# A change to a kernel

A Trainium2 kernel in Tile for eight cores. Each change is traced through the code before it is run; then its result is given, and at the end why.

## The inputs

From the reference program:

~~~python
D_MODEL = 1024
BATCH = 1
SEQ = 512
DEPTH = 1
PLE_DIM = 256
D_MIX = D_MODEL
CONV_WIDTH = D_MIX // 2
CONV_HEADS = 8
POOL_WIDTH = D_MIX - CONV_WIDTH
POOL_WINDOWS = (2, 4, 8, 16)
POOL_GROUP = POOL_WIDTH // len(POOL_WINDOWS)
IN_PROJ_WIDTH = 3 * CONV_WIDTH + POOL_WIDTH
CONV_K = 3
PEER_HEADS = 8
PEER_QDIM = 256
PEER_HALF = PEER_QDIM // 2
N_KEYS = 128
N_EXPERTS = N_KEYS * N_KEYS
PEER_TOPK = 16
TOKEN_BLOCK = 128
EPS = 1e-6
kernel_name = "hybrid_conv_pool_peer_block"
_drawn_inputs = setup_float32
def setup_float32(seed: int = 0) -> dict:
    key = jax.random.key(0)
    ks = jax.random.split(key, 20)
    f32 = jnp.float32
    def nrm(k, shape, scale):
        return jax.random.normal(k, shape, f32) * scale
    def gain(k, shape):
        return 1.0 + 0.05 * jax.random.normal(k, shape, f32)
    return {
        "x": nrm(ks[0], (BATCH, SEQ, D_MODEL), 1.0),
        "p": nrm(ks[1], (DEPTH, BATCH, SEQ, PLE_DIM), 1.0),
        "g_mix": gain(ks[2], (DEPTH, D_MODEL)),
        "w_in": nrm(ks[3], (DEPTH, D_MODEL, IN_PROJ_WIDTH), D_MODEL ** -0.5),
        "conv_w": nrm(ks[4], (DEPTH, CONV_K, CONV_WIDTH), CONV_K ** -0.5),
        "pool_w": nrm(ks[5], (DEPTH, len(POOL_WINDOWS), POOL_GROUP, POOL_GROUP), POOL_GROUP ** -0.5),
        "pool_scale": gain(ks[6], (DEPTH, POOL_WIDTH)),
        "w_o": nrm(ks[7], (DEPTH, D_MIX, D_MODEL), D_MIX ** -0.5),
        "g_ffn": gain(ks[8], (DEPTH, D_MODEL)),
        "w_q": nrm(ks[9], (DEPTH, D_MODEL, PEER_HEADS * PEER_QDIM), D_MODEL ** -0.5),
        "sub_keys": nrm(ks[10], (DEPTH, PEER_HEADS, 2, N_KEYS, PEER_HALF), PEER_HALF ** -0.5),
        "expert_u": nrm(ks[11], (DEPTH, N_EXPERTS, D_MODEL), D_MODEL ** -0.5),
        "expert_v": nrm(ks[12], (DEPTH, N_EXPERTS, D_MODEL), PEER_HEADS ** -0.5),
        "g_ple": gain(ks[13], (DEPTH, D_MODEL)),
        "w_ple_gate": nrm(ks[14], (DEPTH, D_MODEL, D_MODEL), D_MODEL ** -0.5),
        "w_ple_proj": nrm(ks[15], (DEPTH, PLE_DIM, D_MODEL), PLE_DIM ** -0.5),
        "g_final": gain(ks[16], (D_MODEL,)),
    }
def setup_float32(seed=0):
    import zlib
    import numpy as np
    out = dict(_drawn_inputs(seed))
    spreads = {}
    factors = {'g_ple': 7.703}
    for name, (base, spread) in spreads.items():
        noise = np.random.default_rng([zlib.crc32(name.encode()), seed]).standard_normal(out[name].shape)
        drawn = base * np.exp(spread * noise) if base else spread * noise
        out[name] = __import__('jax').numpy.asarray(drawn.astype(out[name].dtype))
    for name, factor in factors.items():
        out[name] = (out[name] * factor).astype(out[name].dtype)
    return out
def setup_inputs():
    return {k: jnp.asarray(v).astype(jnp.bfloat16) for k, v in setup_float32(0).items()}
~~~

## The kernel

This version passes the check below. Parts that the changes do not touch are left out, as marked.

~~~python
import numpy as np
import ml_dtypes
import concourse.bass as bass
import concourse.tile as tile
from concourse import mybir
ALU = mybir.AluOpType
ACTF = mybir.ActivationFunctionType
BF = mybir.dt.bfloat16
F32 = mybir.dt.float32
I32 = mybir.dt.int32
G8 = [list(range(8))]
EPS = 1e-6
SEGS = ((0, 1, 16), (1, 1, 8), (2, 2, 5), (4, 4, 3), (8, 8, 1))
NU1 = 7
NC_ = sum(na * nb for _, na, nb in SEGS)
def input_shard_spec():
    ax = ("core_a", "core_b", "hbm")
    return {
        "p": (None, None, ax, None),
# ... lines 20 to 27 stand in the diff
    out = np.zeros((8, 128, 5, 128), np.float32)
    for g in range(4):
        hw = 1 << g
        lo = np.clip(t - hw, 0, 512)
        hi = np.clip(t + hw, 0, 512)
        m = ((t[:, None] >= lo[None]) & (t[:, None] < hi[None])) / (hi - lo)[None] - np.eye(512)
        blk = lambda i, j: m[128 * i:128 * i + 128, 128 * j:128 * j + 128]
        tab = np.stack([blk(0, 0), blk(1, 1), blk(3, 3), blk(0, 1), blk(2, 1)], 1)
        out[2 * g:2 * g + 2] = tab[None]
    return out.astype(ml_dtypes.bfloat16).reshape(8, 128, 640)
def kernel(tc, ins, outs):
    nc = tc.nc
    out = outs[0]
    pid = nc.sync.partition_id()
# ... lines 42 to 50 left out
            for q in range(16):
                selT[r * 16 + q, c, 16 * c + q] = 1
    sel_d = nc.inline_tensor(selT.astype(ml_dtypes.bfloat16).reshape(128, 256), name="sel_tab")
    from contextlib import ExitStack
    es = ExitStack()
# ... lines 56 to 62 stand in the diff
            return psM.tile(list(shape), F32, name="mm", tag="mm")
        def big(shape=(128, 512), dt=F32):
            return psB.tile(list(shape), dt, name="big", tag="big")
        def tr(shape):
            return psT.tile(list(shape), BF, name="tr", tag="tr")
        dma = nc.sync.dma_start
        ust = es.enter_context(tc.sbuf_pool(name="ust", bufs=7))
        early = tc.sbuf_pool(name="early", bufs=1)
# ... lines 71 to 74 left out
        def pdma(lag=4, eng=None, **kw):
            d = (eng or nc.sync).dma_start(**kw)
            if gate_dma[0] is not None:
                after(d, gate_dma[0])
            if len(paced) >= lag:
                tc.add_manual_dep(d.ins, paced[-lag].ins.name, DEP, reason="pacing")
            paced.append(d)
            return d
        def fill(n, prev=None):
            w = big()
            for _ in range(n):
                m = nc.tensor.matmul(w[:], lhsT=warm[:, 0:128], rhs=warm[:], start=True, stop=True)
                if prev is not None:
                    after(m, prev)
            return m
        def after(a, b):
            tc.add_manual_dep(a.ins, b.ins.name, DEP, reason="order")
        ident = per.tile([128, 128], BF, name="ident")
        dma(out=ident[:], in_=ident_d[:, :])
# ... lines 94 to 97 left out
        dma(out=rows[0:8, :], in_=ins["g_mix"][0].rearrange("(k d) -> k d", d=128))
        dma(out=rows[8:12, :], in_=ins["pool_scale"][0].rearrange("(k d) -> k d", d=128))
        dma(out=rows[12:15, 0:64], in_=ins["conv_w"][0])
        x_sb = ea.tile([128, 4, 1024], BF, name="x_sb", tag="x8")
        xv = ins["x"][0].rearrange("(b p) d -> p b d", p=128)
        w_in = ea.tile([128, 8, 4, 64], BF, name="w_in")
        wiv = ins["w_in"][0].rearrange("(k d) (s c) -> d k s c", d=128, s=4)
        for j in range(4):
            (nc.scalar.dma_start if j % 2 == 0 else dma)(out=x_sb[:, j, :], in_=xv[:, j, :])
        for j, s in ((0, 1), (1, 0), (3, 3), (2, 2)):
            dma(out=w_in[:, :, j, :], in_=wiv[:, :, s, bass.ds(pid * 64, 64)])
        band = ea.tile([128, 5, 128], BF, name="band")
        pdma(out=band[:].rearrange("p a b -> p (a b)"), in_=band_d[bass.ds(pid, 1), :, :].rearrange("o p f -> (o p) f"))
        pwh = ea.tile([128, 8, 128], BF, name="pwh")
        pdma(out=pwh[64:128, :, :], in_=ins["pool_w"][0].rearrange("g (r c) d -> c (g r) d", c=64))
        x_own = per.tile([128, 512], BF, name="x_own")
        for hf in range(2):
            pdma(out=x_own[64 * hf:64 * hf + 64, :], in_=ins["x"][0][bass.ds(pid * 64, 64), 512 * hf:512 * hf + 512])
        woc = ea.tile([128, 4, 1024], BF, name="woc")
        wocv = ins["w_o"][0][0:512].rearrange("(r g p) n -> g r p n", r=8, p=16)
        for g in range(4):
            pdma(out=woc[:, g, :], in_=wocv[g])
        wop = ea.tile([128, 4, 1024], BF, name="wop")
        wov = ins["w_o"][0][512:1024].rearrange("(g d) n -> d g n", d=128)
        for g in range(0, 4, 2):
            pdma(out=wop[:, g:g + 2, :], in_=wov[:, g:g + 2, :])
        pair_s = per.tile([128, 128], F32, name="pair_s")
# ... lines 125 to 136 stand in the diff
        nc.gpsimd.iota(iok_s[:], pattern=[[1, 128]], base=0, channel_multiplier=0)
        iox_s = per.tile([128, 128, 16], BF, name="iox_s")
        nc.gpsimd.iota(iox_s[:], pattern=[[1, 128], [0, 16]], base=0, channel_multiplier=0, allow_small_or_imprecise_dtypes=True)
        identf = per.tile([128, 128], F32, name="identf")
        nc.gpsimd.tensor_copy(identf[:], ident[:])
# ... lines 142 to 147 left out
        def rpow(dst, ssq, n, eps=EPS):
            ms = per.tile([128, n], F32, name="ms", tag=f"ms{n}")
            nc.vector.tensor_scalar(out=ms[:], in0=ssq, scalar1=eps, scalar2=None, op0=ALU.add)
            nc.gpsimd.tensor_tensor(out=dst, in0=ms[:], in1=mhalf[:, 0:n], op=ALU.pow)
        fill(7)
        cols_ps = tr((128, 16))
        nc.tensor.transpose(cols_ps[:], rows[:], ident[0:16, 0:16])
# ... lines 155 to 159 left out
        row_ps = mm()
        for b in range(4):
            t = big((128, 8, 128), BF)
            for k in range(8):
                xm = nc.tensor.transpose(t[:, k, :], x_sb[:, b, 128 * k:128 * k + 128], ident[:])
            if b < 3:
                fill(3, xm)
# ... lines 167 to 170 left out
            nc.scalar.activation(out=sq[:], in_=x_sb[:, b, :], func=ACTF.Square, scale=1.0 / 32, accum_out=ssq[:, b:b + 1])
        for b in (0, 1, 3, 2):
            wv = w_in[:, :, b, :]
            (nc.gpsimd if b % 2 else nc.vector).tensor_tensor(out=wv, in0=wv, in1=cols[:, 0:8].unsqueeze(2).to_broadcast([128, 8, 64]), op=ALU.mult)
        rpow(rstd[:], ssq[:], 4)
        cb_ps = mm()
# ... lines 177 to 191 left out
        row = ea.tile([128, 512], F32, name="row")
# ... lines 193 to 212 left out
        after(nc.vector.tensor_tensor(out=b_sb[:], in0=row[64:128, :], in1=cb_ps[64:128, :], op=ALU.mult), usm)
# ... lines 214 to 236 left out
        pdma(lag=99, out=pair_s[:], in_=pair_d[:, :])
# ... lines 238 to 244 left out
        xom = nc.tensor.matmul(h_ps[:], lhsT=ident[:], rhs=x_own[:], start=True, stop=False, skip_group_check=True)
        after(xom, gate_dma[0])
        fr[0] = xom
        fchain(fill(3, xom))
        yTo = ea.tile([128, 8, 64], BF, name="yTo")
        yTc = ea.tile([128, 4, 64], BF, name="yTc")
        with tc.collective(replica_groups=G8, shared_outs=[yTo[64:128], yTc[:]], sems=2) as cc:
            inc = cc.remote_dma_broadcast_einops(yTc[:], yT[0:64, :], remote_sem=cc.sems[1], rearrange="R (g p) (S t) -> S (R p) g t", sizes={"p": 16})
            inc2 = cc.remote_dma_broadcast_einops(yTo[64:128], yT[64:128, :], remote_sem=cc.sems[0], rearrange="R p (S t) -> S p R t")
            cc.wait_inc(cc.sems[1], inc, acquire=[yTc[:]])
            cc.wait_inc(cc.sems[0], inc2, acquire=[yTo[64:128]])
        py_ps = big((128, 4, 64))
        def conv_mm(rs):
            for r in rs:
                for hf in range(2):
                    fchain(nc.tensor.matmul(h_ps[64 * hf:64 * hf + 64, :], lhsT=yTc[:, r, :], rhs=woc[:, r, 512 * hf:512 * hf + 512],
                                            start=False, stop=False, skip_group_check=True))
        conv_mm((0, 1))
        for g in range(4):
            for rr in range(2):
                fchain(nc.tensor.matmul(py_ps[:, g, :], lhsT=pwh[64:128, 2 * g + rr, :], rhs=yTo[64:128, 2 * g + rr, :], start=(rr == 0), stop=(rr == 1)))
        conv_mm((2, 3))
        yP = ea.tile([128, 4, 64], BF, name="yP")
        nc.vector.tensor_tensor(out=yP[:], in0=py_ps[:], in1=cols[:, 8:12].unsqueeze(2).to_broadcast([128, 4, 64]), op=ALU.mult)
        for g in range(4):
            for hf in range(2):
                hm = nc.tensor.matmul(h_ps[64 * hf:64 * hf + 64, :], lhsT=yP[:, g, :], rhs=wop[:, g, 512 * hf:512 * hf + 512],
                                 start=False, stop=(g == 3), skip_group_check=True)
        def row_rstd(src, nm, mat=pair_s, tie=lambda m: None, half=False, ps=None):
            s1 = per.tile([128, 1], F32, name="s1" + nm)
            sq = per.tile([128, 512], BF, name="sq2", tag="sq2")
            nc.scalar.activation(out=sq[:, 0:src.shape[-1]], in_=src, func=ACTF.Square, scale=(2.0 if half else 1.0) / 32, accum_out=s1[:])
            sp = ps() if ps else psT.tile([128, 1], F32, name="sp", tag="tr")
            m = nc.tensor.matmul(sp[:, 0:1], lhsT=mat[:], rhs=s1[:], start=True, stop=True)
            tie(m)
            r = per.tile([128, 1], F32, name="r" + nm)
            rpow(r[:], sp[:, 0:1], 1, EPS * (4 if half else 1))
            return r, m
        r2, spm = row_rstd(h_ps[:], "ffn")
        hg = per.tile([128, 512], F32, name="hg")
# ... lines 285 to 294 stand in the diff
        for c in range(2):
            xm = nc.tensor.transpose(t[:, c, :], xn2[:].bitcast(F32)[:, 128 * c:128 * c + 128], identf[:])
        xn2T = per.tile([128, 2, 2, 64], F32, name="xn2T")
        nc.vector.tensor_copy(xn2T[:].rearrange("p h c t -> p c h t"), t[:].rearrange("p c (h t) -> p c h t", h=2))
        X2 = [per.tile([128, 8, 128], BF, name=f"X2{n}") for n in range(4)]
        with tc.collective(replica_groups=G8, shared_outs=[x[:] for x in X2], sems=4) as cc:
            xb = xn2T[:].rearrange("p h c t -> p (h c t)").bitcast(BF)
            for n in range(4):
# ... lines 303 to 313 stand in the diff
            if pe_last[0] is not None:
                after(m, pe_last[0])
            pe_last[0] = m
        act_last = [None]
        def achain(m):
            if act_last[0] is not None:
# ... lines 320 to 326 stand in the diff
                    chain(m)
# ... lines 328 to 336 stand in the diff
        def h_block(i, mid=None):
            hp = mm()
# ... lines 339 to 348 stand in the diff
        t = tr((128, 2, 128))
        qT = per.tile([128, 2, 512], BF, name="qT")
        qm0 = None
        q_ps = [mm(), big()]
        for kh in range(4):
            for p in range(2):
                for k in range(2 * kh, 2 * kh + 2):
                    m = qm = nc.tensor.matmul(q_ps[p][:].rearrange("p (r t) -> p r t", r=8), lhsT=wq[:, k // 2, k % 2, 128 * p:128 * p + 128],
                                     rhs=xk(k), start=(k == 0), stop=(k == 7))
                    chain(m)
                    qm0 = qm if k == 0 and p == 0 else qm0
                    if qm0 is qm:
                        after(qm, um)
        gate_dma[0] = qm0
        pdma(lag=99, out=sk[:], in_=ins["sub_keys"][0, 0].rearrange("p n c -> n p c"))
# ... lines 364 to 382 stand in the diff
        gfinB = per.tile([128, 256], BF, name="gfinB")
# ... lines 384 to 390 stand in the diff
                m = nc.tensor.matmul(s_ps[:, b, :], lhsT=qT[:, p, 128 * b:128 * b + 128], rhs=skT[:, p, :], start=True, stop=True)
                chain(m)
            nc.vector.scalar_tensor_tensor(out=sp[:, p, :, :].bitcast(I32), in0=s_ps[:].bitcast(I32), scalar=-128,
                                           in1=iok_s[:].unsqueeze(1).to_broadcast([128, 4, 128]), op0=ALU.bitwise_and, op1=ALU.bitwise_or)
        qT_ev = []
        for p in range(2):
            qT_ev.append(nc.scalar.activation(out=qT[:, p, :].rearrange("c (b S q) -> c S b q", S=8, b=4), in_=q_ps[p][:].rearrange("c (S b q) -> c S b q", S=8, b=4), func=ACTF.Copy))
# ... lines 398 to 406 left out
        for p in range(2):
            for b in range(4):
                m = 2 * b + p
                nc.vector.max(out=v16[:, m, 0:8], in_=sp[:, p, b, :])
                nc.vector.match_replace(out=sp[:, p, b, :], in_to_replace=v16[:, m, 0:8], in_values=sp[:, p, b, :], imm_value=-3.0e38)
                nc.vector.max(out=v16[:, m, 8:16], in_=sp[:, p, b, :])
        v4 = v16[:].rearrange("a (b p) k -> a b p k", p=2)
        code = per.tile([128, 2, 4, 16], I32, name="code")
        vi = v16[:].bitcast(I32).rearrange("a (b p) k -> a b p k", p=2)
# ... lines 416 to 418 left out
        cd = per.tile([128, 4, NC_], I32, name="cd")
        o = 0
        for a0, na, nb in SEGS:
            def bc(x0, x1):
                return (x0[:, :, a0:a0 + na].unsqueeze(3).to_broadcast([128, 4, na, nb]),
                        x1[:, :, 0:nb].unsqueeze(2).to_broadcast([128, 4, na, nb]))
            i0, i1 = bc(v4[:, :, 0, :], v4[:, :, 1, :])
            nc.vector.tensor_tensor(out=cs[:, :, o:o + na * nb].rearrange("p b (x y) -> p b x y", x=na), in0=i0, in1=i1, op=ALU.add)
            i0, i1 = bc(code[:, 0, :, :], code[:, 1, :, :])
            nc.vector.tensor_tensor(out=cd[:, :, o:o + na * nb].rearrange("p b (x y) -> p b x y", x=na), in0=i0, in1=i1, op=ALU.bitwise_or)
            o += na * nb
        cmx = per.tile([128, 4], F32, name="cmx")
        mx = nc.vector.tensor_copy(cmx[:], cs[:, :, 0])
        nc.vector.scalar_tensor_tensor(out=cs[:], in0=cs[:], scalar=1.0, in1=cmx[:].unsqueeze(2).to_broadcast([128, 4, NC_]),
                                       op0=ALU.subtract, op1=ALU.subtract)
        nc.vector.scalar_tensor_tensor(out=cs[:].bitcast(I32), in0=cs[:].bitcast(I32), scalar=-16384, in1=cd[:],
# ... lines 435 to 440 left out
        tvi = tv[:].bitcast(I32)
        ij = per.tile([128, 2, 4, 16], I32, name="ij")
# ... lines 443 to 445 left out
        nc.vector.tensor_scalar(out=tc_[:].bitcast(I32), in0=tvi, scalar1=-16384, scalar2=8192, op0=ALU.bitwise_and, op1=ALU.bitwise_or)
        ex = per.tile([128, 4, 16], F32, name="ex")
        nc.scalar.activation(out=ex[:], in_=tc_[:], func=ACTF.Exp, bias=one_s[:])
        zs = per.tile([128, 4], F32, name="zs")
        nc.vector.reduce_sum(out=zs[:], in_=ex[:], axis=mybir.AxisListType.X)
# ... lines 451 to 454 left out
        nc.vector.tensor_tensor(out=L[:, :, 2, :], in0=ex[:], in1=rz[:].unsqueeze(2).to_broadcast([128, 4, 16]), op=ALU.mult)
        LT = per.tile([48, 8, 4, 16], BF, name="LT")
        t = tr((48, 4, 128))
        def lt_block():
            for b in range(4):
                m = nc.tensor.transpose(t[:, b, :], L[:, b, :, :].rearrange("p v k -> p (v k)"), ident[:])
                chain(m)
# ... lines 462 to 480 stand in the diff
            for i in range(0, 16, n):
                av = aH[:, c, i:i + n, :, :]
                nc.vector.tensor_tensor(out=av, in0=av, in1=Gr[c][:, :, 16 * i:16 * i + 16 * n].rearrange("p r (i t) -> p i r t", t=16), op=ALU.mult)
        def v_steps(c):
            P = reuse[:, 14336 + 1024 * (c % 2):15360 + 1024 * (c % 2)]
            for hf in range(2):
                vp = big()
                for i in range(16):
                    m = nc.tensor.matmul(vp[:], lhsT=aH[:, c, i, :, :].rearrange("p r q -> p (r q)"), rhs=V[:, i, 512 * hf:512 * hf + 512],
# ... lines 490 to 513 stand in the diff
                B = late.tile([128, 128, 16], BF, name="B", tag="B", bufs=2)
                def bcl(v):
                    return LTo[:, v, 16 * c:16 * c + 16].unsqueeze(1).to_broadcast([128, 128, 16])
                nc.vector.tensor_tensor(out=A0[:], in0=iox_s[:], in1=bcl(0), op=ALU.is_equal)
                nc.vector.tensor_tensor(out=A[:], in0=A0[:], in1=bcl(2), op=ALU.mult)
                nc.vector.tensor_tensor(out=B[:], in0=iox_s[:], in1=bcl(1), op=ALU.is_equal)
                Gs = late.tile([128, 8, 256], BF, name="Gs", tag="Gs", bufs=2)
                Gsv = Gs[:].rearrange("p r (i t) -> p (r i) t", t=16)
                for q in range(4):
                    gp = big((128, 4, 128))
                    for tt in range(4):
                        m = nc.tensor.matmul(gp[:, tt, :], lhsT=B[:, :, 4 * q + tt], rhs=A[:, :, 4 * q + tt], start=True, stop=True)
                        chain(m)
                    achain(nc.scalar.activation(out=Gsv[:, :, 4 * q:4 * q + 4], in_=gp[:].rearrange("p t i -> p i t"), func=ACTF.Copy))
                    if q == 3:
# ... lines 529 to 548 stand in the diff
        wg = reuse[:, 2048:10240].rearrange("p (q e n) -> p q e n", q=4, e=2)
        wgv = ins["w_ple_gate"][0].rearrange("(q p e) n -> p q e n", q=4, e=2)
        for q in range(4):
            for e in range(2):
# ... lines 553 to 682 stand in the diff
~~~

## The check

Each version is built for the chip and then run in the instruction-level simulator with its race detector on. The run must end, and the outputs must be finite and agree with the reference within bounds. A version can fail by a data race, a semaphore race, a deadlock, NaN or inf, wrong values, a read of memory that it has not written, or a refusal by the build. The simulator fills memory that was never written with NaN and refuses most reads of bytes that still belong to an earlier tile. Tile gives a tile its slot at its first write; tiles of one tag take their slots in the order in which the code first writes them, while other ready work may be reordered; a deadlock over slots is found when the kernel is built.

## Change 1, to the kernel above

~~~diff
--- before.py
+++ after.py
@@ -20,8 +20,6 @@
         "conv_w": (None, None, ax),
         "w_q": (None, None, ax),
         "sub_keys": (None, ax, None, None, None),
-        "expert_u": (None, ax, None),
-        "expert_v": (None, ax, None),
     }
 def _band():
     t = np.arange(512)
@@ -56,7 +54,8 @@
     with es:
         per = es.enter_context(tc.sbuf_pool(name="per", bufs=1))
         psT = es.enter_context(tc.psum_pool(name="psT", bufs=1))
-        psU = es.enter_context(tc.psum_pool(name="psU", bufs=2))
+        psU = es.enter_context(tc.psum_pool(name="psU", bufs=1))
+        xu = psU.tile([128, 2, 512], F32, name="xu")
         psM = es.enter_context(tc.psum_pool(name="psM", bufs=2))
         psB = es.enter_context(tc.psum_pool(name="psB", bufs=3))
         def mm(shape=(128, 512)):
@@ -125,12 +124,12 @@
         rowb = lambda nm, src, lag=4: [pdma(lag=lag, out=nm[64 * hf:64 * hf + 64, :], in_=src[512 * hf:512 * hf + 512].unsqueeze(0).to_broadcast([64, 512])) for hf in range(2)]
         gf = per.tile([128, 512], BF, name="gf")
         UT = per.tile([128, 16, 4, 128], F32, name="UT", tag="UT")
-        uv = ins["expert_u"][0].rearrange("(i j) d -> j i d", j=128)
+        uv = ins["expert_u"][0].rearrange("(c i j) d -> c j i d", c=8, j=128)
         us = []
         def load_u(i0, i1):
             for i in range(i0, i1):
                 u = ust.tile([128, 1024], BF, name="u", tag="u")
-                pdma(lag=99 if i < 7 else 3, out=u[:], in_=uv[:, i, :])
+                pdma(lag=99 if i < 7 else 3, out=u[:], in_=uv[bass.ds(pid, 1), :, i, :].rearrange("o p f -> (o p) f"))
                 us.append(u)
         load_u(0, 1)
         iok_s = per.tile([128, 128], I32, name="iok_s")
@@ -285,10 +284,10 @@
         nc.vector.tensor_tensor(out=hg[:], in0=gf[:], in1=h_ps[:], op=ALU.mult)
         h = per.tile([128, 512], F32, name="h")
         nc.scalar.activation(out=h[:], in_=h_ps[:], func=ACTF.Copy)
-        hB = per.tile([128, 256], F32, name="hB")
-        nc.gpsimd.memset(hB[:], 0.0)
-        for qd in range(4):
-            dma(out=hB[32 * qd:32 * qd + 16, :], in_=h[64 * (qd // 2) + 48:64 * (qd // 2) + 64, 256 * (qd % 2):256 * (qd % 2) + 256])
+        hq = [per.tile([128, 256], F32, name=f"hq{g}") for g in range(2)]
+        for g in range(2):
+            for qd in range(4):
+                dma(out=hq[g][32 * qd:32 * qd + 32, :], in_=h[64 * (qd // 2) + 32 * g:64 * (qd // 2) + 32 * g + 32, 256 * (qd % 2):256 * (qd % 2) + 256])
         xn2 = per.tile([128, 512], BF, name="xn2")
         nc.vector.tensor_scalar(out=xn2[:], in0=hg[:], scalar1=r2[:], scalar2=None, op0=ALU.mult)
         t = psT.tile([128, 2, 128], F32, name="trf", tag="tr")
@@ -303,11 +302,14 @@
                 inc = cc.remote_dma_broadcast_einops(X2[n][:], xb[:, 128 * n:128 * n + 128], remote_sem=cc.sems[n], repeat="R p f -> S p R f")
                 cc.wait_inc(cc.sems[n], inc, acquire=[X2[n][:]])
         early.__exit__(None, None, None)
+        xq = per.tile([128, 256], BF, name="xq")
+        for qd in range(4):
+            dma(out=xq[32 * qd:32 * qd + 32, :], in_=xn2[64 * (qd // 2) + 32:64 * (qd // 2) + 64, 256 * (qd % 2):256 * (qd % 2) + 256])
         late = es.enter_context(tc.sbuf_pool(name="late", bufs=1, reuse_waits="tile"))
         X2v = [x[:].rearrange("p r (t e) -> p r t e", e=2) for x in X2]
         def xk(k):
             return X2v[k // 2][:, :, :, k % 2]
-        aH = per.tile([128, 4, 16, 8, 16], BF, name="aH")
+        aH = per.tile([128, 3, 16, 8, 16], BF, name="aH")
         UTb = UT[:].rearrange("p i q j -> p (i q j)").bitcast(BF).rearrange("p (i q j e) -> p i q j e", i=16, q=4, e=2)
         pe_last = [None]
         def chain(m):
@@ -320,7 +322,7 @@
                 after(m, act_last[0])
             act_last[0] = m
         def u_block(i, prev=None):
-            t = psU.tile([128, 4, 128], F32, name="ut", tag="ut")
+            t = xu[:, i % 2, :].rearrange("p (q j) -> p q j", q=4)
             for q in range(4):
                 um = m = nc.tensor.transpose(t[:, q, :], us[i][:].bitcast(F32)[:, 128 * q:128 * q + 128], identf[:])
                 if prev is None:
@@ -328,9 +330,9 @@
                 else:
                     after(m, prev)
             if i == 5:
-                nc.vector.tensor_copy(UT[:, i, :, :], t[:])
+                nc.vector.tensor_copy(UT[:, i, :, :], t)
             else:
-                m = nc.scalar.copy(UT[:, i, :, :], t[:])
+                m = nc.scalar.copy(UT[:, i, :, :], t)
                 if prev is None:
                     achain(m)
             return um
@@ -339,10 +341,10 @@
             for k in range(8):
                 if k == 4 and mid is not None:
                     mid()
-                m = nc.tensor.matmul(hp[:].rearrange("p (r t) -> p r t", r=8), lhsT=UTb[:, i, k // 2, :, k % 2], rhs=xk(k),
+                m = nc.tensor.matmul(hp[:, 0:384].rearrange("p (r t) -> p r t", r=8), lhsT=UTb[:, i, k // 2, :, k % 2], rhs=xk(k)[:, :, 0:48],
                                      start=(k == 0), stop=(k == 7))
                 chain(m)
-            achain(nc.scalar.activation(out=aH[:, :, i, :, :].rearrange("p c r q -> p r c q"), in_=hp[:].rearrange("p (r c q) -> p r c q", r=8, c=4), func=ACTF.Gelu_apprx_tanh))
+            achain(nc.scalar.activation(out=aH[:, :, i, :, :].rearrange("p c r q -> p r c q"), in_=hp[:, 0:384].rearrange("p (r c q) -> p r c q", r=8, c=3), func=ACTF.Gelu_apprx_tanh))
         for i in range(NU1):
             um = u_block(i, hm if i < 2 else spm if i < 4 else xm)
         skT = per.tile([128, 2, 128], BF, name="skT")
@@ -364,19 +366,19 @@
         for p in range(2):
             chain(nc.tensor.transpose(t[:, p, :], sk[:, p, :], ident[:]))
         nc.vector.tensor_copy(skT[:], t[:])
-        load_u(7, 16)
+        load_u(7, 14)
         sel = per.tile([128, 4, 64], BF, name="sel")
         pdma(lag=2, out=sel[:].rearrange("p a b -> p (a b)"), in_=sel_d[:, :])
         V = per.tile([128, 16, 1024], BF, name="V")
-        vv = ins["expert_v"][0].rearrange("(i j) d -> j i d", j=128)
-        for i in range(16):
-            pdma(lag=2, out=V[:, i, :], in_=vv[:, i, :])
+        vv = ins["expert_v"][0].rearrange("(c i j) d -> c j i d", c=8, j=128)
+        def load_v(i0, i1):
+            for i in range(i0, i1):
+                pdma(lag=2, out=V[:, i, :], in_=vv[bass.ds(pid, 1), :, i, :].rearrange("o p f -> (o p) f"))
+        load_v(0, 5)
+        load_u(14, 16)
+        load_v(5, 16)
         pT_in = per.tile([64, 256], BF, name="pT_in")
         pdma(lag=2, out=pT_in[:], in_=ins["p"][0, 0])
-        gple = per.tile([128, 512], BF, name="gple")
-        rowb(gple, ins["g_ple"][0])
-        gfin = per.tile([128, 512], BF, name="gfin")
-        rowb(gfin, ins["g_final"])
         rowq = lambda nm, src: [pdma(lag=2, out=nm[32 * qd:32 * qd + 32, :], in_=src[256 * qd:256 * qd + 256].unsqueeze(0).to_broadcast([32, 256])) for qd in range(4)]
         gpleB = per.tile([128, 256], BF, name="gpleB")
         rowq(gpleB, ins["g_ple"][0])
@@ -384,7 +386,7 @@
         rowq(gfinB, ins["g_final"])
         quar_s = per.tile([128, 128], F32, name="quar_s")
         pdma(lag=2, out=quar_s[:], in_=quar_d[:, :])
-        sp = late.tile([128, 2, 4, 128], F32, name="sp")
+        sp = late.tile([128, 2, 4, 128], F32, name="sp", tag="sp")
         def s_block(p):
             s_ps = big((128, 4, 128))
             for b in range(4):
@@ -462,19 +464,71 @@
         u_block(9)
         h_block(6, mid=lt_block)
         nc.vector.tensor_copy(LT[:].rearrange("p S b q -> p b S q"), t[:].rearrange("p b (S q) -> p b S q", S=8))
-        hhl = per.tile([128, 2, 256], BF, name="hhl")
-        a_ = nc.gpsimd.tensor_copy(hhl[:, 0, :], hB[:])
-        after(a_, mx)
-        nc.gpsimd.tensor_tensor(out=hhl[:, 1, :], in0=hB[:], in1=hhl[:, 0, :], op=ALU.subtract)
+        hhl = [per.tile([128, 2, 256], BF, name=f"hhl{g}") for g in range(2)]
+        for g in range(2):
+            a_ = nc.gpsimd.tensor_copy(hhl[g][:, 0, :], hq[g][:])
+            after(a_, mx)
+            nc.gpsimd.tensor_tensor(out=hhl[g][:, 1, :], in0=hq[g][:], in1=hhl[g][:, 0, :], op=ALU.subtract)
         LTo = per.tile([128, 3, 64], BF, name="LTo")
         with tc.collective(replica_groups=G8, shared_outs=[LTo[:]], sems=1) as cc:
             inc = cc.remote_dma_broadcast_einops(LTo[:], LT[:].rearrange("p S b q -> p (S b q)"), remote_sem=cc.sems[0],
                                                  rearrange="R (v k) (S t) -> S (R k) v t", sizes={"k": 16, "v": 3})
             cc.wait_inc(cc.sems[0], inc, acquire=[LTo[:]])
+        idf = per.tile([128, 16], F32, name="idf")
+        nc.vector.scalar_tensor_tensor(out=idf[:], in0=LTo[:, 0, 48:64], scalar=128.0, in1=LTo[:, 1, 48:64], op0=ALU.mult, op1=ALU.add)
+        idx = per.tile([128, 16], I32, name="idx")
+        nc.vector.tensor_copy(idx[:], idf[:])
+        gw = per.tile([128, 16], F32, name="gw")
+        nc.vector.tensor_copy(gw[:], LTo[:, 2, 48:64])
+        Gz = per.tile([128, 16, 32], BF, name="Gz")
+        nc.gpsimd.memset(Gz[:], 0.0)
+        hs = per.tile([128, 16], F32, name="hs")
+        gact = per.tile([128, 16], F32, name="gact")
+        Ug, Vg = [], []
+        def fetch(dst, tab, t):
+            nc.gpsimd.indirect_dma_start(out=dst, out_offset=None, in_=ins[tab][0], in_offset=bass.IndirectOffsetOnAxis(ap=idx[:, t:t + 1], axis=0))
+        def fetch_u(n=1):
+            for _ in range(n):
+                if len(Ug) < 16:
+                    g = ust.tile([128, 1024], BF, name="u", tag="u")
+                    fetch(g[:], "expert_u", len(Ug))
+                    Ug.append(g)
+        vslot = []
+        def fetch_v(n=1):
+            for _ in range(n):
+                t = len(Vg)
+                if t < 16:
+                    if t % 2 == 0:
+                        tag = ("A", "A", "B", "B", "Gs", "Gs", "A0", "sp")[t // 2]
+                        vslot.append(late.tile([128, 2, 1024], BF, name=f"vg{t}", tag=tag, bufs=2 if tag in ("A", "B", "Gs") else 1))
+                    dst = vslot[-1][:, t % 2, :]
+                    fetch(dst, "expert_v", t)
+                    Vg.append(dst)
+        junk = late.tile([128, 1024], BF, name="junk")
+        def tokens():
+            for t in range(16):
+                for a in range(2):
+                    for b in range(2):
+                        qd = 2 * b + a
+                        m = nc.tensor.matmul(xu[:, b, 256 * a:256 * a + 256], lhsT=ident[32 * qd:32 * qd + 32, 32 * qd + 16 + t:32 * qd + 17 + t].to_broadcast([32, 128]),
+                                             rhs=xq[32 * qd:32 * qd + 32, :], start=True, stop=True, tile_position=(32 * qd, 0))
+                        chain(m)
+                nc.vector.scalar_tensor_tensor(out=junk[:], in0=xu[:].rearrange("p b f -> p (b f)"), scalar=1.0, in1=Ug[t][:], op0=ALU.mult, op1=ALU.mult,
+                                               accum_out=hs[:, t:t + 1])
+                fetch_u()
+                fetch_v(2 if t > 4 else 1)
+                if t % 8 == 7:
+                    sl = slice(t - 7, t + 1)
+                    nc.scalar.activation(out=gact[:, sl], in_=hs[:, sl], func=ACTF.Gelu_apprx_tanh)
+                    for n in range(t - 7, t + 1):
+                        pass
+                    gz = Gz[:].rearrange("p t m -> p (t m)")[:, 33 * (t - 7) + 16:33 * t + 17:33]
+                    nc.vector.tensor_tensor(out=gz, in0=gact[:, sl], in1=gw[:, sl], op=ALU.mult)
+                yield
         for i in (7,):
             u_block(i + 3)
             h_block(i)
-        Gr = [late.tile([128, 8, 256], BF, name=f"Gr{c}") for c in range(4)]
+        Gr = [late.tile([128, 8, 256], BF, name=f"Gr{c}") for c in range(3)]
         Pc = [g[:].rearrange("p r f -> p (r f)")[:, 0:1024] for g in Gr]
         def gate_mul(c, parts=1):
             n = 16 // parts
@@ -490,24 +544,28 @@
                                          start=(i == 0), stop=(i == 15))
                     chain(m)
                     if i == 15:
-                        o = 512 * hf
-                        if hf == 0:
+                        if hf == 0 and c < 2:
                             nc.vector.tensor_copy(P[:, 0:512], vp[:])
                         else:
-                            nc.scalar.activation(out=P[:, 512:1024], in_=vp[:], func=ACTF.Copy)
+                            nc.scalar.activation(out=P[:, 512 * hf:512 * hf + 512], in_=vp[:], func=ACTF.Copy)
                     yield P
+        toks = tokens()
+        step = [0]
         def run(g, n=99):
             for _ in range(n):
                 if next(g, None) is None:
                     return
+                step[0] += 1
+                if step[0] % 5 == 0:
+                    next(toks, None)
         def send(c):
             P = reuse[:, 14336 + 1024 * (c % 2):15360 + 1024 * (c % 2)]
-            w = 512 if c == 3 else 1024
+            w = 512 if c == 2 else 1024
             with tc.collective(replica_groups=G8, shared_outs=[Pc[c]], sems=1024 // w) as cc:
                 for n in range(1024 // w):
                     inc = cc.remote_dma_broadcast_einops(Pc[c][:, w * n:w * n + w], P[:, w * n:w * n + w], remote_sem=cc.sems[n], rearrange="R (S q) f -> S (R q) f")
                     cc.wait_inc(cc.sems[n], inc, acquire=[Pc[c][:, w * n:w * n + w]])
-        with tc.collective(replica_groups=G8, shared_outs=[g[:] for g in Gr], sems=4) as cc:
+        with tc.collective(replica_groups=G8, shared_outs=[g[:] for g in Gr], sems=3) as cc:
             def grid(c):
                 A0 = late.tile([128, 128, 16], BF, name="A0", tag="A0", bufs=1)
                 A = late.tile([128, 128, 16], BF, name="A", tag="A", bufs=2)
@@ -529,20 +587,19 @@
                         inc = cc.remote_dma_broadcast_einops(Gr[c][:], Gs[:], remote_sem=cc.sems[c], rearrange="R p S f -> S p R f")
                         cc.wait_inc(cc.sems[c], inc, acquire=[Gr[c][:]])
                     yield
-            subs = (x for c in range(4) for x in grid(c))
+            subs = (x for c in range(3) for x in grid(c))
             for i in range(8, 16):
                 if i + 3 < 16:
                     u_block(i + 3)
                 h_block(i, mid=(lambda: next(subs, None)) if i > 8 else None)
                 next(subs, None)
+                fetch_u(2 if i < 10 else 1)
+            for _ in subs:
+                pass
             reuse = per.tile([128, 16384], BF, name="reuse", tag="UT")
             gate_mul(0, 4)
+            fetch_v(2)
             v0 = v_steps(0)
-            for _ in range(3):
-                run(v0, 4)
-                next(subs, None)
-            for _ in subs:
-                pass
             run(v0)
         wpp = reuse[:, 0:2048].rearrange("p (k n) -> p k n", k=2)
         pdma(out=wpp, in_=ins["w_ple_proj"][0].rearrange("(k d) n -> d k n", d=128))
@@ -553,130 +610,101 @@
                 pdma(lag=2, out=wg[:, q, e, :], in_=wgv[:, q, e, :])
         send(0)
         gate_mul(1)
-        run(v_steps(1))
-        send(1)
+        v1 = v_steps(1)
+        run(v1, 20)
         t = tr((128, 2, 64))
         for k in range(2):
             chain(nc.tensor.transpose(t[:, k, :], pT_in[:, 128 * k:128 * k + 128], ident[0:64, 0:64]))
         ppT = per.tile([128, 2, 64], BF, name="ppT")
         nc.vector.tensor_copy(ppT[:], t[:])
-        ppTB = per.tile([128, 2, 32], BF, name="ppTB")
-        nc.gpsimd.memset(ppTB[:], 0.0)
-        nc.vector.tensor_copy(ppTB[:, :, 0:16], t[:, :, 48:64])
+        run(v1)
+        send(1)
         gate_mul(2)
         v2 = v_steps(2)
         run(v2, 6)
-        pp_ps = mm()
-        for k in range(2):
-            for hf in range(2):
-                chain(nc.tensor.matmul(pp_ps[64 * hf:64 * hf + 64, :], lhsT=ppT[:, k, :], rhs=wpp[:, k, 512 * hf:512 * hf + 512],
-                                       start=(k == 0), stop=(k == 1)))
-        pph = late.tile([128, 512], F32, name="pph")
-        nc.vector.tensor_scalar(out=pph[:], in0=pp_ps[:], scalar1=0.5, scalar2=None, op0=ALU.mult)
-        ppB_ps = mm((128, 256))
-        for k in range(2):
+        pphq = []
+        for g in range(2):
+            pp_ps = mm((128, 256))
+            for k in range(2):
+                for qd in range(4):
+                    chain(nc.tensor.matmul(pp_ps[32 * qd:32 * qd + 32, :], lhsT=ppT[:, k, 32 * g:32 * g + 32], rhs=wpp[:, k, 256 * qd:256 * qd + 256],
+                                           start=(k == 0), stop=(k == 1), tile_position=(0, 32 * qd)))
+            pph = late.tile([128, 256], BF, name=f"pph{g}")
+            nc.vector.tensor_scalar(out=pph[:], in0=pp_ps[:], scalar1=0.5, scalar2=None, op0=ALU.mult)
+            pphq.append(pph)
+        fin = reuse[:, 10240:14336].rearrange("p (h f) -> p h f", h=4)
+        def add_h(o, g):
+            for n in range(2):
+                chain(nc.tensor.matmul(o[:], lhsT=ident[:], rhs=hhl[g][:, n, :], start=(n == 0), stop=False, skip_group_check=True))
+        def add_p(o, c, w, last):
             for qd in range(4):
-                chain(nc.tensor.matmul(ppB_ps[32 * qd:32 * qd + 32, :], lhsT=ppTB[:, k, :], rhs=wpp[:, k, 256 * qd:256 * qd + 256],
-                                       start=(k == 0), stop=(k == 1), tile_position=(0, 32 * qd)))
-        pphB = late.tile([128, 256], F32, name="pphB")
-        nc.vector.tensor_scalar(out=pphB[:], in0=ppB_ps[:], scalar1=0.5, scalar2=None, op0=ALU.mult)
-        run(v2)
-        send(2)
-        gate_mul(3)
-        v3 = v_steps(3)
-        run(v3, 4)
-        o_ps = mm()
-        for c in range(3):
-            if c == 2:
-                run(v3, 4)
-            for hf in range(2):
-                chain(nc.tensor.matmul(o_ps[64 * hf:64 * hf + 64, :], lhsT=sel[:, c, :], rhs=Pc[c][:, 512 * hf:512 * hf + 512],
-                                       start=(c == 0), stop=(c == 2)))
-        h2 = per.tile([128, 512], F32, name="h2")
-        nc.vector.tensor_tensor(out=h2[:], in0=h[:], in1=o_ps[:], op=ALU.add)
-        h2b = per.tile([128, 512], BF, name="h2b")
-        nc.vector.tensor_tensor(out=h2b[:], in0=h2[:], in1=gple[:], op=ALU.mult)
-        run(v3, 6)
-        r3, _ = row_rstd(h2[:], "ple", tie=chain, half=True, ps=mm)
-        t = psT.tile([128, 2, 128], F32, name="trf", tag="tr")
-        for c in range(2):
-            chain(nc.tensor.transpose(t[:, c, :], h2b[:].bitcast(F32)[:, 128 * c:128 * c + 128], identf[:]))
-        hT = per.tile([128, 2, 2, 64], F32, name="hT")
-        nc.scalar.copy(hT[:].rearrange("p c h t -> p (c h t)"), t[:].rearrange("p c x -> p (c x)"))
-        hTv = hT[:].rearrange("p c h t -> p (c h t)").bitcast(BF).rearrange("p (c h t e) -> p c h t e", c=2, h=2, e=2)
-        run(v3, 5)
-        gt_ps = mm()
-        for k in range(8):
-            for hf in range(2):
-                chain(nc.tensor.matmul(gt_ps[64 * hf:64 * hf + 64, :], lhsT=hTv[:, (k // 2) % 2, k // 4, :, k % 2], rhs=wg[:, k // 2, k % 2, 512 * hf:512 * hf + 512],
-                                       start=(k == 0), stop=(k == 7)))
-        h2p = late.tile([128, 512], F32, name="h2p")
-        nc.vector.tensor_tensor(out=h2p[:], in0=h2[:], in1=pph[:], op=ALU.add)
-        th = late.tile([128, 512], F32, name="th")
-        nc.scalar.activation(out=th[:], in_=gt_ps[:], func=ACTF.Tanh, scale=r3[:])
-        nc.vector.tensor_tensor(out=th[:], in0=th[:], in1=pph[:], op=ALU.mult)
-        h3 = late.tile([128, 512], F32, name="h3")
-        nc.vector.tensor_tensor(out=h3[:], in0=th[:], in1=h2p[:], op=ALU.add)
-        run(v3, 11)
-        r4, _ = row_rstd(h3[:], "fin", tie=chain, ps=mm)
-        run(v3)
-        res = per.tile([128, 512], BF, name="res")
-        nc.vector.scalar_tensor_tensor(out=res[:], in0=h3[:], scalar=r4[:], in1=gfin[:], op0=ALU.mult, op1=ALU.mult)
-        oB_ps = mm((128, 256))
-        for n in range(2):
-            chain(nc.tensor.matmul(oB_ps[:], lhsT=ident[:], rhs=hhl[:, n, :], start=(n == 0), stop=False, skip_group_check=True))
-        send(3)
-        fin = reuse[:, 10240:14336].rearrange("p (r f) -> p r f", r=8)
-        finB = reuse[:, 0:2048].rearrange("p (r f) -> p r f", r=8)
-        with tc.collective(replica_groups=G8, shared_outs=[fin, finB], sems=6) as cc:
-            incs = []
-            for a in range(2):
-                sl = slice(64 * a, 64 * a + 48)
-                incs.append(cc.remote_dma_broadcast_einops(fin[sl], res[sl, :], remote_sem=cc.sems[5 * a], repeat="R p f -> S p R f"))
-            for a in range(2):
-                cc.wait_inc(cc.sems[5 * a], incs[a], acquire=[fin[64 * a:64 * a + 48]])
-            for _ in range(7):
-                chain(fill(1))
-            for qd in range(4):
-                chain(nc.tensor.matmul(oB_ps[32 * qd:32 * qd + 32, :], lhsT=sel[:, 0, 0:32], rhs=Pc[3][:, 256 * qd:256 * qd + 256],
-                                       start=False, stop=True, skip_group_check=True, tile_position=(0, 32 * qd)))
-            for _ in range(2):
-                chain(fill(1))
-            hbB = late.tile([128, 256], BF, name="hbB")
-            nc.vector.tensor_tensor(out=hbB[:], in0=gpleB[:], in1=oB_ps[:], op=ALU.mult)
+                chain(nc.tensor.matmul(o[32 * qd:32 * qd + 32, :], lhsT=sel[:, w, 0:32], rhs=Pc[c][:, 256 * qd:256 * qd + 256],
+                                       start=False, stop=last, skip_group_check=True, tile_position=(0, 32 * qd)))
+        def finish(o, g, idle):
+            hb = late.tile([128, 256], BF, name=f"hb{g}")
+            nc.vector.tensor_tensor(out=hb[:], in0=gpleB[:], in1=o[:], op=ALU.mult)
+            s1m = idle(0)
             t = psT.tile([128, 128], F32, name="trf", tag="tr")
-            chain(nc.tensor.transpose(t[:], hbB[:].bitcast(F32), identf[:]))
-            r3B, _ = row_rstd(oB_ps[:], "pleB", mat=quar_s, tie=chain, half=True, ps=big)
-            hTB = late.tile([128, 128], F32, name="hTB")
-            nc.vector.tensor_copy(hTB[:], t[:])
-            hTBv = hTB[:].bitcast(BF).rearrange("p (q m e) -> p q m e", q=4, e=2)
-            h2pB = late.tile([128, 256], F32, name="h2pB")
-            nc.vector.tensor_tensor(out=h2pB[:], in0=pphB[:], in1=oB_ps[:], op=ALU.add)
-            chain(fill(1))
-            gtB_ps = mm((128, 256))
+            chain(nc.tensor.transpose(t[:], hb[:].bitcast(F32), identf[:]))
+            hT = late.tile([128, 128], F32, name=f"hT{g}")
+            nc.vector.tensor_copy(hT[:], t[:])
+            r3, _ = row_rstd(o[:], f"ple{g}", mat=quar_s, tie=chain, half=True, ps=big)
+            hTv = hT[:].bitcast(BF).rearrange("p (q m e) -> p q m e", q=4, e=2)
+            h2p = late.tile([128, 256], BF, name=f"h2p{g}")
+            nc.vector.tensor_tensor(out=h2p[:], in0=pphq[g][:], in1=o[:], op=ALU.add)
+            idle(1)
+            gt_ps = mm((128, 256))
             for k in range(8):
                 for qo in range(4):
-                    chain(nc.tensor.matmul(gtB_ps[32 * qo:32 * qo + 32, :], lhsT=hTBv[:, k // 2, :, k % 2], rhs=wg[:, k // 2, k % 2, 256 * qo:256 * qo + 256],
+                    chain(nc.tensor.matmul(gt_ps[32 * qo:32 * qo + 32, :], lhsT=hTv[:, k // 2, :, k % 2], rhs=wg[:, k // 2, k % 2, 256 * qo:256 * qo + 256],
                                            start=(k == 0), stop=(k == 7), tile_position=(0, 32 * qo)))
-            thB = late.tile([128, 256], F32, name="thB")
-            nc.scalar.activation(out=thB[:], in_=gtB_ps[:], func=ACTF.Tanh, scale=r3B[:])
-            nc.vector.tensor_tensor(out=thB[:], in0=thB[:], in1=pphB[:], op=ALU.mult)
-            h3B = late.tile([128, 256], F32, name="h3B")
-            nc.vector.tensor_tensor(out=h3B[:], in0=thB[:], in1=h2pB[:], op=ALU.add)
-            hgB = late.tile([128, 256], F32, name="hgB")
-            nc.vector.tensor_tensor(out=hgB[:], in0=h3B[:], in1=gfinB[:], op=ALU.mult)
-            r4B, _ = row_rstd(h3B[:], "finB", mat=quar_s, tie=chain, ps=big)
-            resB = late.tile([128, 256], BF, name="resB")
-            nc.vector.tensor_scalar(out=resB[:], in0=hgB[:], scalar1=r4B[:], scalar2=None, op0=ALU.mult)
-            if True:
+            th = late.tile([128, 256], BF, name=f"th{g}")
+            nc.scalar.activation(out=th[:], in_=gt_ps[:], func=ACTF.Tanh, scale=r3[:])
+            nc.vector.tensor_tensor(out=th[:], in0=th[:], in1=pphq[g][:], op=ALU.mult)
+            h3 = late.tile([128, 256], BF, name=f"h3{g}")
+            nc.vector.tensor_tensor(out=h3[:], in0=th[:], in1=h2p[:], op=ALU.add)
+            hg_ = late.tile([128, 256], BF, name=f"hg{g}")
+            nc.vector.tensor_tensor(out=hg_[:], in0=h3[:], in1=gfinB[:], op=ALU.mult)
+            idle(2)
+            r4, _ = row_rstd(h3[:], f"fin{g}", mat=quar_s, tie=chain, ps=big)
+            res = late.tile([128, 256], BF, name=f"res{g}")
+            nc.vector.tensor_scalar(out=res[:], in0=hg_[:], scalar1=r4[:], scalar2=None, op0=ALU.mult)
+            return res
+        def gather(cc, g, res):
+            incs = []
+            for hf in range(2):
                 for qd in range(4):
-                    sl = slice(32 * qd, 32 * qd + 16)
-                    inc = cc.remote_dma_broadcast_einops(finB[sl], resB[sl, :], remote_sem=cc.sems[1 + qd], repeat="R p f -> S p R f")
-                    cc.wait_inc(cc.sems[1 + qd], inc, acquire=[finB[sl]])
-        ov = out[0].rearrange("(r t) (a f) -> a t r f", r=8, a=2)
-        for a in range(2):
-            for rr in range(2):
-                dma(out=ov[a][0:48, 4 * rr:4 * rr + 4, :], in_=fin[64 * a:64 * a + 48, 4 * rr:4 * rr + 4, :])
-        ovB = out[0].rearrange("(r c t) (a f) -> c a t r f", r=8, c=4, a=4)
-        for qd in range(4):
-            (dma if qd != 1 else nc.scalar.dma_start)(out=ovB[3][qd], in_=finB[32 * qd:32 * qd + 16, :, :])
+                    inc = cc.remote_dma_broadcast_einops(fin[:, 2 * g + hf, 256 * qd:256 * qd + 256], res[32 * qd + 16 * hf:32 * qd + 16 * hf + 16, :],
+                                                         remote_sem=cc.sems[2 * g + hf], repeat="R p f -> S (R p) f")
+                    incs.append(inc)
+            for hf in range(2):
+                cc.wait_inc(cc.sems[2 * g + hf], sum(incs[4 * hf:4 * hf + 4]), acquire=[fin[:, 2 * g + hf, :]])
+        o_ps = mm((128, 256))
+        add_h(o_ps, 0)
+        add_p(o_ps, 0, 0, False)
+        run(v2, 3)
+        add_p(o_ps, 1, 1, True)
+        resA = finish(o_ps, 0, lambda n: run(v2, (2, 5, 9)[n]))
+        run(v2)
+        for _ in toks:
+            pass
+        oB_ps = mm((128, 256))
+        add_h(oB_ps, 1)
+        for t in range(16):
+            for qd in range(4):
+                chain(nc.tensor.matmul(oB_ps[32 * qd:32 * qd + 32, :], lhsT=Gz[:, t, :], rhs=Vg[t][:, 256 * qd:256 * qd + 256],
+                                       start=False, stop=False, skip_group_check=True, tile_position=(0, 32 * qd)))
+        send(2)
+        with tc.collective(replica_groups=G8, shared_outs=[fin], sems=4) as cc:
+            gather(cc, 0, resA)
+            for _ in range(3):
+                chain(fill(1))
+            add_p(oB_ps, 2, 0, True)
+            def idle(n):
+                for _ in range((1, 1, 0)[n]):
+                    chain(fill(1))
+            gather(cc, 1, finish(oB_ps, 1, idle))
+        for g in range(2):
+            ov = out[0].rearrange("(r c t) f -> c r t f", r=8, c=4)
+            for hf in range(2):
+                dma(out=ov[2 * g + hf], in_=fin[:, 2 * g + hf, :])
~~~

### Trace

1. Hunks in order.
- Spec: `expert_u` and `expert_v` lose their shard entry, so `ins` holds all 16384 rows.
- `psU`: two one-bank slots become one tile `xu` `[128,2,512]` F32, two banks.
- `uv`/`vv`: indexed by `pid`. The order of `load_u` and `load_v` changes.
- `hB` becomes `hq[0..1]`, and `xq` is new. `aH`, `Gr` and `grid` go from 4 to 3 chunks. `h_block` covers 48 tokens per core.
- `gple` and `gfin` are removed. `sp` gets a tag. `hhl` is doubled.
- `idf`, `idx`, `gw`, `Gz`, `hs`, `gact`, `junk`, `fetch_u`, `fetch_v` and `tokens` are new.
- `run` steps `toks` every fifth step. `send` splits at chunk 2.
- The tail becomes two 32-token groups, with `finish`, `gather`, `fin` `[128,4,1024]` and four semaphores.

2. PSUM banks: psT 1 + xu 2 + psM 2 + psB 3 = 8, the same as before. `u_block` writes bank `i % 2` of `xu`, and `UT` copies read the same view.

3. Does the unsharded table give the same rows? `"(c i j) d -> c j i d"` with c=8, j=128 gives i=16. `uv[bass.ds(pid, 1), :, i, :]` is rows 2048·pid+128·i+j, the old shard. `pid` is a sync register and `pdma` defaults to `nc.sync`, so the register and queue agree.

4. `h_block`: `hp[:, 0:384]` as r=8, t=48, and `xk(k)[:, :, 0:48]` is `[128,8,48]`. The activation reads r=8, c=3, q=16 and `aH[:, :, i]` is `[128,3,8,16]`. Shapes agree.

5. Index arithmetic. `LTo` partitions are (R k), 8 heads × 16 picks, and its columns are the 64 own tokens. `idf` = 128·LTo[0]+LTo[1], at most 16383, exact in fp32. The grid uses v=0 as the i value and v=1 as the j row, so i·128+j matches step 3. `Gz` is addressed at 33·n+16 = 32·n+(16+n). For t=7 the slice 16:248:33 has 8 elements. For t=15, 280:512:33 ends at 511, also 8. Row 16+n of group 1 is token 48+n, as `hq[1]` rows are tokens 32+j.

6. `ust` slots: are the `Ug` tiles a deadlock? Seven slots; `Ug[k]` is the tile after `us[15]` by k+1, so it needs `us[9+k]` released for k<7. At i=8 `u_block(11)` precedes Ug0 and Ug1, which need us9 and us10. At i=12 `u_block(15)` precedes Ug6, which needs us15. Ug7 (i=13) needs Ug0, read by token 0, traced at step 5 of `v0`. Token 0 needs `Ug[0]`, `xq` and PE order. `v0` needs `gate_mul(0)`, that is `Gr[0]`, whose send was traced in the fourth grid yield, before Ug7. Even a Pool queue held in order by Ug7 leaves token 0 reachable. No cycle appears.

7. `vslot` tags: `[128,2,1024]` BF is 4096 bytes. A, B and A0 are 128·16·2 = 4096; Gs is 8·256·2 = 4096; `sp` is 2·4·128·4 = 4096. Fetch counts: 2 first, then 1 for each of t=0..4 (7 in all), then 2 each: 9, 11, 13, 15, 16 by t=9. All 16 are written before the `Vg[t]` loop. Tokens: 32 steps of v0 give 6, 64 give 12, and step 80 gives the sixteenth. `for _ in toks` drains any rest.

8. `run`: `next(g, None) is None` remains safe since `v_steps` yields `P`. `v2` steps: 6+3+2+5+9 = 25, then the rest. In group 0's `finish`, the open `vp` plus one `row_rstd` tile take two `big` slots, within 3. `mm` holds `o_ps` and `gt_ps`, within 2.

9. Accumulation in `o_ps`: `add_h` n=0 starts over 128 partitions and 256 columns, and all later writers use `start=False`. `add_p` writes quadrants by column tile. Column tiles touching disjoint partitions of a bank are allowed. Group 0 takes chunks 0 and 1 at w=0 and 1; group 1 takes chunk 2 at w=0 and `Gz` at rows 16–31. Sums are complete.

10. `gather`: source rows `32*qd+16*hf` +16, destination (R p) = 128 partitions, columns 256·qd. Four increments per semaphore, and the wait takes their sum, so no partial set meets it. `fin` at 10240:14336 misses `wg` (2048:10240) and `P` (14336 on). How `wait_inc` represents `inc` is not printed; the sum presumes a number.

11. Space: `aH` −4096, `gple`/`gfin` −2048, `Gr` −4096 and the F32 tail tiles removed, against `junk` +2048, `Gz` +1024, `hq` +1024, `hhl` +1024, `xq` +512. The total shrinks.

12. The token matmuls. `tile_position=(32 * qd, 0)` with K=32 puts each of the four in its own row tile, output `xu[:, b, 256*a:...]`, all 128 partitions. By hand for t=0: (a=0,b=0) qd=0, row tile 0, bank 0 columns 0–255; (0,1) qd=2, row tile 64, bank 1; (1,0) qd=1, row tile 32, bank 0 columns 256–511; (1,1) qd=3, row tile 96, bank 1. Values are right: row 16+t of `xq` is token 48+t, and 512b+256a = 256·qd. Are the two writes to bank 0 ordered in time? `chain(m)` adds only an edge between two matmuls, so issue order. "TensorE: Matmul & The Clock Gate" says matmuls in different row groups run concurrently, starting about 4 ns apart. With N=256, each streams over 100 ns, so qd=1 starts while qd=0 still writes bank 0. One matmul in between does not separate them.

13. What closes that? "PSUM — Partial Sum Buffer" says different row tiles may not access one bank at the same time, that software must synchronise them, and that such pairs raise a collision or give wrong sums. Disjoint columns do not help. Both halves are slices of one bank of `xu`, so no separate bank per row tile exists, and no semaphore stands between these two PE instructions. The same holds for qd=2 and qd=3 in bank 1, at t=7 and t=15 alike. The interleaving by `b` delays the overlap but does not remove it.

14. Remaining: the vector read of `xu` has one PSUM input and one SBUF input, legal, and spans two banks in one read. `hs` is F32, so accumulation is not low precision. bf16 `h2p`, `h3` and `hg_` add roundings near 0.4%, mild beside a bf16 output.

15. Weighing: indices, slots, semaphores and shapes close. The one unclosed place is step 12, two row tiles in one bank with only queue order between them, met from the first token. Whether the detector treats PE writes across row tiles as concurrent is the main doubt; if it takes queue order as completion, this version should pass. The forecast is a PSUM bank conflict, held with limited confidence.

Verdict before the run: it fails with a data race (chance of passing: 46 in 100).

### Result

The version failed with a data race.

~~~text
concourse.bass_interp.WorkerRaceCondition: Worker process crashed during simulation: 2 (exit code 1), 3 (exit code 1), 4 (exit code 1), 5 (exit code 1), 6 (exit code 1), 8 (exit code 1)
Worker 2 raised bass_rust.PsumBankConflict: PSUM bank conflict (core 1): PE WRITE(xu_105) and the earlier PE WRITE(xu_105) both use PSUM bank 1, partitions 0-31, and nothing orders them: the earlier instruction is PE instruction #721 and engine PE is only synchronized with PE instructions through #661. PSUM collision: two Tensor Engine matmuls from different row tiles (stationary operands at SBUF partitions 0 and 32, tiling mode 32x128) write the same PSUM bank quadrant (partitions 0-127 and 0-127) without ordering. The PE array runs different row tiles of one tiling mode concurrently; on trn2 [cut]
Prior Instruction I-1044 :  PE Matmult out=[dt.float32@xu_105_set:[[1024, 128], [1, 256]]] in=[dt.bfloat16@xq_442_set:[[256, 32], [1, 256]], dt.bfloat16@ident_118_set+16:[[128, 32], [0, 128]]] start_tensor_calc=True stop_tensor_calc=True tile_size=(32, 128) tile_position=(0, 0) ldweights=False  layer=timed_kernel
Current Instruction I-1046 :  PE Matmult out=[dt.float32@xu_105_set+256:[[1024, 128], [1, 256]]] in=[dt.bfloat16@xq_442_set+8192:[[256, 32], [1, 256]], dt.bfloat16@ident_118_set+4144:[[128, 32], [0, 128]]] start_tensor_calc=True stop_tensor_calc=True tile_size=(32, 128) tile_position=(32, 0) ldweights=False  layer=timed_kernel
Prior Instruction Traceback:
File "kernel.py", line 603, in kernel
run(v0)
File "kernel.py", line 560, in run
next(toks, None)
File "kernel.py", line 513, in tokens
m = nc.tensor.matmul(xu[:, b, 256 * a:256 * a + 256], lhsT=ident[32 * qd:32 * qd + 32, 32 * qd + 16 + t:32 * qd + 17 + t].to_broadcast([32, 128]),
Current Instruction Trace
~~~

## Trying a fix

Steps 12 and 13 found it. In the message, instruction I-1044 is qd=0 (tile_position (0, 0), `xu` offset 0) and I-1046 is qd=1 (tile_position (32, 0), offset 256). Both use bank 1 of the message, bank 0 of `xu`, and PE is synchronized only through #661, before #721.

~~~diff
--- before.py
+++ after.py
@@ -511,6 +511,6 @@
                     for b in range(2):
                         qd = 2 * b + a
-                        m = nc.tensor.matmul(xu[:, b, 256 * a:256 * a + 256], lhsT=ident[32 * qd:32 * qd + 32, 32 * qd + 16 + t:32 * qd + 17 + t].to_broadcast([32, 128]),
-                                             rhs=xq[32 * qd:32 * qd + 32, :], start=True, stop=True, tile_position=(32 * qd, 0))
+                        m = nc.tensor.matmul(xu[:, b, 256 * a:256 * a + 256], lhsT=ident[:, 32 * qd + 16 + t:32 * qd + 17 + t].to_broadcast([128, 128]),
+                                             rhs=xq[:], start=True, stop=True)
                         chain(m)
                 nc.vector.scalar_tensor_tensor(out=junk[:], in0=xu[:].rearrange("p b f -> p (b f)"), scalar=1.0, in1=Ug[t][:], op0=ALU.mult, op1=ALU.mult,
~~~

Each matmul now contracts over all 128 partitions, so no two row tiles exist and queue order suffices. Column 32*qd+16+t of `ident` holds a single one, at that row, so the same row of `xq` is broadcast exactly; the four DMAs write all of `xq`, so no NaN enters. Slots and space stay unchanged. What remains is a fault that the first token hid: the summed counts in `gather`, the later fetches into reused slots, or the bf16 tail. Chance of passing: 78 in 100.

The patched version passed the check.

The pass confirms that the conflict between `qd=0` and `qd=1` is gone and that the rest of change 1 holds in the simulator; the patched version was not run on a chip. The patch cures the fault, since the four matmuls of a token no longer use different row tiles. One bank per row tile would need four banks for `xu`, and all eight are taken.

## Why change 1 failed

The rule is in the message and on the Trainium skill's PSUM page: matmuls from different row tiles may not write one bank at the same time, and software must order them. Queue order on PE, which is all that `chain(m)` adds, does not. Before the change, `psU` tiles were written only by the full-height transposes of `u_block`, so no second row tile met them.

The hazard is real on the chip: the PSUM page measured such a pairing as error 1004 at four or more fp32 columns per matmul; here each writes 256. This kernel on a chip: not run.

The trace in hindsight. Step 12 decided it, with the right pair in the right bank at `t=0`, and step 13 closed it by the rule. Recounted, these hold: index slices 16:248:33 and 280:512:33 have 8 elements each; fetches are 7, then 9, 11, 13, 15, 16; `v2` is given 25 steps before its rest; the PSUM pools take 8 banks.

Step 14's claim that the bf16 roundings are mild was a judgement; the patched version passes with those lines. Step 10 left open what `inc` is; the unchanged `sum(incs[4 * hf:4 * hf + 4])` passed too. Step 15's doubt, whether the detector takes queue order across row tiles as completion, is answered by the message: it does not. Step 6's tracing of slots is borne out by the patched version, which built with the same slots.

To carry over. When small matmuls are packed at different row positions of the PE array, check that no two row tiles of one tiling mode write the same PSUM bank quadrant without a wait or an explicit drain between them; disjoint columns and PE issue order are not enough.
